# A change to a kernel

A Trainium2 kernel in raw Bass. Each change is traced through the code before it is run; then its result is given, and at the end why.

## The inputs

From the reference program:

~~~python
D_MODEL = 1024
BATCH = 1
SEQ = 128
DEPTH = 2
DEC_BATCH = 1
DEC_SEQ = 512
PAST_LEN = 128
GRID_W = 64
D_SSM = 1024
HEAD_DIM_SSM = 64
N_HEADS_SSM = D_SSM // HEAD_DIM_SSM
N_GROUPS_SSM = 4
D_STATE = 128
D_CONV = 5
SSD_CHUNK = 128
CONV_DIM = D_SSM + 2 * N_GROUPS_SSM * D_STATE
D_GMLP = 1024
N_GROUPS_GMLP = 8
GMLP_GROUP_DIM = D_GMLP // N_GROUPS_GMLP
GMLP_CHUNK = 128
IN_SIZES = (CONV_DIM, D_SSM, 2 * N_HEADS_SSM, D_GMLP, D_GMLP, D_GMLP, D_MODEL, D_MODEL)
D_IN = CONV_DIM + D_SSM + 2 * N_HEADS_SSM + 3 * D_GMLP + 2 * D_MODEL
EPS = 1e-6
kernel_name = 'hybrid_ssd_gmlp_diffusion_step'
_drawn_inputs = setup_inputs
def setup_inputs(seed: int = 0) -> dict:
    key = jax.random.key(seed)
    ks = jax.random.split(key, 24)
    nrm = jax.random.normal
    f32 = jnp.float32
    dt_lo = CONV_DIM + D_SSM
    dt_hi = dt_lo + 2 * N_HEADS_SSM
    w_in = nrm(ks[5], (DEPTH, D_MODEL, D_IN), f32) * D_MODEL ** -0.5
    w_in = w_in.at[:, :, dt_lo:dt_hi].multiply(0.1)
    dt_init = jnp.exp(jax.random.uniform(ks[8], (DEPTH, 2, N_HEADS_SSM), f32,
                                         np.log(1e-3), np.log(1e-1)))
    dt_bias = dt_init + jnp.log(-jnp.expm1(-dt_init))
    return {
        'x_prompt': nrm(ks[0], (BATCH, SEQ, D_MODEL), f32),
        'x_sample': nrm(ks[1], (DEC_BATCH, DEC_SEQ, D_MODEL), f32),
        'state_ssm': 0.5 * nrm(ks[2], (DEC_BATCH, DEPTH, 2, N_HEADS_SSM, HEAD_DIM_SSM, D_STATE), f32),
        'c': nrm(ks[3], (DEC_BATCH, D_MODEL), f32),
        'c_ctx': nrm(ks[4], (D_MODEL,), f32),
        'w_ada': nrm(ks[6], (DEPTH, D_MODEL, 3 * D_MODEL), f32) * 0.5 * D_MODEL ** -0.5,
        'b_ada': 0.01 * nrm(ks[7], (DEPTH, 3 * D_MODEL), f32),
        'norm_w': 1.0 + 0.1 * nrm(ks[9], (DEPTH, D_MODEL), f32),
        'w_in': w_in,
        'conv_w': nrm(ks[10], (DEPTH, D_CONV, CONV_DIM), f32) * D_CONV ** -0.5,
        'conv_b': 0.01 * nrm(ks[11], (DEPTH, CONV_DIM), f32),
        'dt_bias': dt_bias,
        'a_log': jnp.log(jax.random.uniform(ks[12], (DEPTH, 2, N_HEADS_SSM), f32, 1.0, 16.0)),
        'd_skip': 1.0 + 0.1 * nrm(ks[13], (DEPTH, N_HEADS_SSM), f32),
        'ssm_norm_w': 1.0 + 0.1 * nrm(ks[14], (DEPTH, D_SSM), f32),
        'w_out_m': nrm(ks[15], (DEPTH, D_SSM, D_MODEL), f32) * D_SSM ** -0.5,
        'sgu_ln_w': 1.0 + 0.1 * nrm(ks[16], (DEPTH, D_GMLP), f32),
        'sgu_ln_b': 0.1 * nrm(ks[17], (DEPTH, D_GMLP), f32),
        'w_sp': nrm(ks[18], (DEPTH, N_GROUPS_GMLP, GMLP_CHUNK, GMLP_CHUNK), f32) * GMLP_CHUNK ** -0.5,
        'b_sp': 1.0 + 0.1 * nrm(ks[19], (DEPTH, N_GROUPS_GMLP, GMLP_CHUNK), f32),
        'w_out_g': nrm(ks[20], (DEPTH, D_GMLP, D_MODEL), f32) * D_GMLP ** -0.5,
        'w_out': nrm(ks[21], (DEPTH, D_MODEL, D_MODEL), f32) * D_MODEL ** -0.5,
        'final_norm_w': 1.0 + 0.1 * nrm(ks[22], (D_MODEL,), f32),
    }
def setup_inputs(seed=0):
    import zlib
    import numpy as np
    out = dict(_drawn_inputs(seed))
    spreads = {}
    factors = {'conv_b': 2.886,
     'd_skip': 12.576,
     'sgu_ln_w': 5.518,
     'sgu_ln_b': 4.897,
     'b_sp': 5.325,
     'ssm_norm_w': 2.768}
    for name, (base, spread) in spreads.items():
        noise = np.random.default_rng([zlib.crc32(name.encode()), seed]).standard_normal(out[name].shape)
        drawn = base * np.exp(spread * noise) if base else spread * noise
        out[name] = __import__('jax').numpy.asarray(drawn.astype(out[name].dtype))
    for name, factor in factors.items():
        out[name] = (out[name] * factor).astype(out[name].dtype)
    return out
~~~

## The kernel

This version passes the check below. Parts that the changes do not touch are left out, as marked.

~~~python
from contextlib import ExitStack
import concourse.bass as bass
from concourse import mybir
P = 128
DEPTH, DM = 2, 1024
KC = DM // P
CTX, LAT = 128, 512
TOK = CTX + LAT
HALF = TOK // 2
GW, GH = 64, LAT // 64
NCH = TOK // P
NH, HD, NG = 16, 64, 4
# ... lines 13 to 16 left out
CW = CTX + PAD + LAT
LAT0 = CTX + PAD
RAW = CW + 2 * PAD
PITCH = (RAW + 7) // 8 * 8
# ... lines 21 to 30 left out
T_UZ, T_G, T_ZM, T_M, T_OUT = 24, 40, 56, 64, 80
GLM_AT = (T_M, T_M + 1) + tuple(T_M + 2 * j for j in range(2, 8))
OM_AT = (T_M + 2, T_M + 3) + tuple(T_M + 2 * j + 1 for j in range(2, 8))
RAWT = NRAW = 3
DTG = 4
WQ = 4
KS = [k + KC // 2 * half for k in range(KC // 2) for half in (0, 1)]
def accumulator_uses():
    uses, count, at = {}, [0, 0], 0
# ... lines 40 to 42 left out
    for L in range(DEPTH):
        for p in range(NT):
# ... lines 45 to 47 left out
                    first = t
                    take(t)
                    at = 1 - at
                uses[t] = uses[first]
                continue
# ... lines 53 to 62 stand in the diff
    if p in CONV_AT:
        return 1 + CONV_AT.index(p)
    if p in V_AT:
        return 17 + V_AT.index(p)
    if p >= T_OUT or p < T_G:
# ... lines 68 to 72 left out
    return 49 + 4 * ((p - T_G) // 2) + (p - T_G) % 2
# ... lines 74 to 95 left out
B_AT = [divmod(8 * T_G + 6 * b, 8) for b in range(NU + 2)]
B_AT = [(T_G - 2, 4), (T_G - 1, 8)] + [(p, k + 1) for p, k in B_AT[2:]]
# ... lines 98 to 102 left out
JOBS_FIRST = [(0, q, h) for h in (0, 1) for q in (1, 0)]
NF = len(JOBS_FIRST)
JOBS_LATER = [(0, 2, 0), (0, 2, 1)] + [(1, q, h) for q in (1, 0, 2) for h in (0, 1)]
# ... lines 106 to 129 left out
class Chain:
# ... lines 131 to 138 left out
    def link(self, ins):
        self.mark(ins)
        self.wait()
def build(nc, xT, wts, wada, cT, bada, normw, finalw, ssmw, convw, dtb, alog, dskip, lnw, lnb,
# ... lines 143 to 151 left out
        at = pos[0]
# ... lines 153 to 155 left out
    def place(name, shape, at, dt=F32):
# ... lines 157 to 185 left out
    xr = place("xr", [P, KC, TOK], r_x)
# ... lines 187 to 197 left out
    dts = place("dts", [P, KC, 2, 32], r_t + 28 * PITCH)
# ... lines 199 to 211 left out
    c_buf = [place(f"c_buf{i}", [P, TOK], r_c + i * TOK * 4) for i in range(5)]
    dtw = place("dtw", [P, KC, 32], r_c + TOK * 4)
# ... lines 214 to 240 left out
    mods = new("mods", [P, DEPTH * 3, 2, KC])
# ... lines 242 to 247 left out
    dtb_sb = new("dtb_sb", [P, DEPTH])
# ... lines 249 to 260 left out
    bsh = new("bsh", [P, RAWT + 1, 2])
    sel = new("sel", [P, 32])
    acc = [ctx.enter_context(nc.psum_tensor(f"acc{i}", [P, 2, 512], F32)) for i in range(2)]
    X = [ctx.enter_context(nc.psum_tensor(f"X{i}", [P, 512], F32)) for i in range(4)]
# ... lines 265 to 267 left out
    w_split, tile_done, w_go = sem("w_split"), sem("tile_done"), sem("w_go")
# ... lines 269 to 275 left out
    pre_in = [sem(f"pre_in{i}") for i in range(2 * NF)]
    row_mm, row_out, job_read = sem("row_mm"), sem("row_out"), sem("job_read")
    c_in, ct_ready, sc_ready = sem("c_in"), sem("ct_ready"), sem("sc_ready")
    sq_ready, sq_used, ssq_ready, stat_ready = sem("sq_ready"), sem("sq_used"), sem("ssq_ready"), sem("stat_ready")
    root_ready, rstd_ready, rbc_ready = sem("root_ready"), sem("rstd_ready"), sem("rbc_ready")
# ... lines 281 to 300 left out
    amul_ready, rs_ready = sem("amul_ready"), sem("rs_ready")
    phi_ready, plo_ready, sh_ready = sem("phi_ready"), sem("plo_ready"), sem("sh_ready")
    part_ready, part_out, sum_ready = sem("part_ready"), sem("part_out"), sem("sum_ready")
    dtrow_ready, raw_ready = sem("dtrow_ready"), sem("raw_ready")
# ... lines 305 to 309 left out
    xf_stored, xf_in = [sem("xf_stored0"), sem("xf_stored1")], [sem("xf_in0"), sem("xf_in1")]
    fin_ready, mga_in, fw_ready = sem("fin_ready"), sem("mga_in"), sem("fw_ready")
    mga_out = [sem("mga_out0"), sem("mga_out1")]
    s_act, s_dve, s_pool = sem("s_act"), sem("s_dve"), sem("s_pool")
    def ada_first(n):
# ... lines 315 to 320 stand in the diff
        return ap.bitcast(F32)
    def chunk_off(c):
        return 0 if c == 0 else LAT0 + P * (c - 1)
    def xcols(pair, c):
        return pair[1][:, 0:P] if c == 0 else pair[0][:, P * (c - 1):P * c]
    def sq_base(n):
        return 7 * n - max(n - 1, 0) // 2
    def evacuated(eng, t):
        eng.wait_ge(acc_free[ACC_USES[t][0]], ACC_USES[t][1] + 1)
    def raw_buf(p):
        return c_buf[2 if p in ("dt", 2) else 3]
    def halves(buf):
        return buf[:, 0:TOK].rearrange("p (b n) -> p b n", b=2)
    def store_y(eng, n):
        part, (k0, k1) = [(part, ks) for part in range(len(LAST)) for ks in LAST_KS[part]][n]
        rows = slice(P * LAST[part][0], P * LAST[part][1])
        eng.dma_start(yT[:, k0:k1, rows], xr[:, k0:k1, rows]).then_inc(out_done, 16)
    block = ctx.enter_context(nc.Block())
    @block.sync
    def _(sp):
        def weight(t, slot):
            L, p = divmod(t, NT)
            at = L * (N_TILES) + weight_at(p)
            dst, src = w_st[:, slot, :], wts[at, :, :]
            if p in V_AT:
                n, part = VKS * P, V_AT.index(p) % VT
                dst = dst.rearrange("p (t n) -> p t n", t=VT)
                src = wts[at - part:at - part + VT, :, n * part:n * (part + 1)].rearrange("t p n -> p t n")
            sp.dma_start(dst, src).then_inc(w_landed[slot], 16)
        def ada(n):
            if n >= 2:
                sp.wait_ge(ada_used, n - 1)
            L, q, hf = JOBS_LATER[n // 4]
            sp.dma_start(ada_st[:, n % 2, :, :], wada[L, q, hf, n % 4, :, :, :]).then_inc(ada_in[n % 2], 16)
        def dt_weight(L):
            sp.dma_start(dtw[:, :, :], wts[L * (N_TILES), :, :].rearrange("p (k n) -> p k n", n=P)[:, :, 0:32])\
                .then_inc(dtw_in, 16)
        def b_gather(L, g):
            sp.wait_ge(tile_done, L * NT + RAWT)
# ... lines 360 to 366 left out
        def x_gather(L, j):
# ... lines 368 to 376 left out
            sp.dma_start(xf_dram[:, j, 0:CTX], xo[:, j % 2, 0:CTX]).then_inc(xf_stored[j % 2], 16)
            sp.dma_start(xf_dram[:, j, CTX:TOK], xo[:, j % 2, LAT0:LAT0 + LAT]).then_inc(xf_stored[j % 2], 16)
        def load_consts():
            for dst, src in ((convw_sb, convw), (dtb_sb, dtb), (finalw_sb, finalw), (ssmw_sb, ssmw),
                             (dskip_sb, dskip), (lnw_sb, lnw)):
                dst = dst[0:32] if dst is dtb_sb else dst[:]
                sp.dma_start(dst, src).then_inc(consts_in, 16)
        sp.dma_start(c_sb[:, :, :], cT).then_inc(c_in, 16)
        sp.dma_start(xr[:, 0:KC // 2, :], xT[:, 0:KC // 2, :]).then_inc(x_half, 16)
        sp.dma_start(xr[:, KC // 2:KC, :], xT[:, KC // 2:KC, :]).then_inc(x_in, 16)
        sp.dma_start(bada_sb[:, :, :], bada).then_inc(norm_in, 16)
        sp.dma_start(normw_sb[:, :, :], normw).then_inc(norm_in, 16)
        sp.dma_start(ea[:, :], alog).then_inc(norm_in, 16)
        for n in range(4 * NF):
            L, q, hf = JOBS_FIRST[n // 4]
            sp.dma_start(ada_first(n), wada[L, q, hf, n % 4, :, :, :]).then_inc(pre_in[n // 2], 16)
# ... lines 393 to 399 stand in the diff
            sp.wait_ge(w_split, WQ * (t - 1))
            weight(t, t % 2)
            for g in BG_AT.get(p, ()):
                b_gather(L, g)
            if p in XG_AT:
                x_gather(L, XG_AT[p])
            if p == XG_LAST + 1:
                for half in xf_stored:
                    sp.wait_ge(half, 32 * KC // 2 * (L + 1))
# ... lines 409 to 411 left out
            j = (p - T_G - 5) // 2
            if 0 <= j < KC and p == T_G + 2 * j + 5:
                evacuated(sp, L * NT + T_G + 2 * j + 1)
                sp.dma_start(mga_dram[:, j, :], c_buf[(1, 4)[j % 2]][:, :]).then_inc(mga_out[j % 2], 16)
            if p == T_ZM + 1:
                sp.wait_ge(tile_done, L * NT + T_ZM)
                for half in xf_stored:
                    sp.wait_ge(half, 32 * KC // 2 * (L + 1))
                for i, k in enumerate((slice(0, KC // 2), slice(KC // 2, KC))):
                    sp.dma_start(xf[:, k, :], xf_dram[:, k, :]).then_inc(xf_in[i], 16)
            if p == T_ZM + 5:
                sp.wait_ge(tile_done, L * NT + T_ZM)
                for half in mga_out:
                    sp.wait_ge(half, 16 * KC // 2 * (L + 1))
                sp.dma_start(mga[:, :, :], mga_dram).then_inc(mga_in, 16)
            if L < DEPTH - 1 and p == T_OUT + 3:
                evacuated(sp, L * NT + OM_AT[KC - 1])
# ... lines 429 to 441 left out
    def _(pool):
        own = Chain(pool, s_pool)
# ... lines 444 to 457 left out
        def split(slot, landed, done):
            pool.wait_ge(w_landed[slot], landed)
            if done is not None:
                pool.wait_ge(tile_done, done)
                pool.sem_inc(w_go, 1)
# ... lines 463 to 485 left out
    def _(pe):
        mm = nc.tensor.matmul
        def acc_ready(t):
            at, n = ACC_USES[t]
            if n > 0:
                pe.wait_ge(acc_free[at], n)
        def v_tile(t, part, ready=None, hooks=()):
# ... lines 493 to 495 left out
            if part == 0:
                if j > 0:
                    pe.wait_ge(v_made, 2 * L + j)
                if ready is not None:
                    pe.wait_ge(hpre_ready, 8 * (ready[2] + 1))
            step = 0
            for i in range(VKS):
                k = VKS * part + i
                pe.wait_ge(w_split, WQ * t + 3 + i)
                if ready is not None:
                    for r in ready[0:2]:
                        pe.wait_ge(r, 8 * ready[2] + k + 1)
                for c, out in outs:
# ... lines 509 to 513 left out
                    if k == 0 and c == 0:
                        acc_ready(t)
                    for n, (w, x) in enumerate(((w_hi, h_hi), (w_lo, h_hi), (w_hi, h_lo))):
                        last = mm(out.rearrange("p (t n) -> p t n", t=VT), x[:, k, P * c:P * (c + 1)],
# ... lines 518 to 520 left out
                    if step == VKS * NCH:
                        last.then_inc(tile_done, 1)
# ... lines 523 to 525 left out
        def tile(t, hi, lo, ready=None, hooks=(), more=0, ks=KS):
            acc_ready(t)
            for n, k in enumerate(ks):
                last = chunk(t, k, hi, lo, ready, more)
                if n == KC - 1:
                    last.then_inc(tile_done, 1)
# ... lines 532 to 536 left out
        def chunk(t, k, hi, lo, ready=None, more=0):
            a, s, cols = acc_of(t), t % 2, slice(k * P, (k + 1) * P)
            split_in(t, k)
            for n, (w, x) in enumerate(((w_hi, hi), (w_lo, hi), (w_hi, lo))):
                if ready is not None and n != 1:
                    pe.wait_ge(ready[n // 2], 8 * ready[2] + k + 1)
                for hf in range(2):
                    n1 = HALF + hf * more
                    last = mm(a[:, hf, 0:n1], w[:, s, cols], x[:, k, hf * HALF:hf * HALF + n1],
# ... lines 546 to 582 stand in the diff
            sums = job_part[:, :, :].rearrange("p v (j b) -> p b v j", b=4)
            for b in range(4):
                last = mm(X[2][32 * b:32 * b + 32, 0:8].rearrange("p (v j) -> p v j", v=2), sel[:, :], sums[:, b, :, :],
                          start=True, stop=True)
            last.then_inc(ada_mm, 1)
        def keep_pace(n):
            for _ in range(n):
                mm(acc[0][:, 1, 0:2 * P], ident[:, :], tri[:, :, :].rearrange("p d n -> p (d n)"), start=True, stop=True)
# ... lines 591 to 600 stand in the diff
                    pe.wait_ge(pre_in[(at + k // 2) // 2], 32)
                last = mm(job_rows(n)[32 * j:32 * j + 32, :], scp[:, k, :], ada_first(at + k // 2)[:, k % 2, :],
                          start=(k < DTG), stop=(k >= DTG))
            if k == KC - 1:
# ... lines 605 to 614 stand in the diff
            pe.wait_ge(ssq_ready, n + 1)
            for c in range(NCH):
                last = mm(X[0][:, c:c + 1], ssq[:, P * c:P * (c + 1)], ones[:, 0:1], start=True, stop=True)
            last.then_inc(stat_ready, 1)
        def stat_part(n):
            pe.wait_ge(ssq_ready, n + 1)
            for c in range(NCH):
                last = mm(X[0][:, c:c + 1], ssq[:, P * c:P * (c + 1)], ones[:, 0:1], start=True, stop=True)
            last.then_inc(part_ready, 1)
        def stat_last(n):
            pe.wait_ge(part_out, n // 2)
            pe.wait_ge(sq_ready, 8 * n + KC)
            for c in range(NCH):
                last = mm(X[0][:, 8 + c:9 + c], c_buf[3][:, P * c:P * (c + 1)], ones[:, 0:1], start=True, stop=True)
            last.then_inc(stat_ready, 1)
        def last_tiles(t, hi, lo):
            for part, (c0, c1) in enumerate(LAST):
                rows = slice(P * c0, P * c1)
                for j in range(2):
                    a, s = acc_of(t + j), (t + j) % 2
                    if part == 0:
                        acc_ready(t + j)
                    for at, k in enumerate(KS):
                        if part == 0:
                            split_in(t + j, k)
                        cols = slice(k * P, (k + 1) * P)
                        for n, (w, x) in enumerate(((w_hi, hi), (w_lo, hi), (w_hi, lo))):
                            last = mm(a[:, part, 0:P * (c1 - c0)], w[:, s, cols], x[:, k, rows],
# ... lines 643 to 649 left out
                    last.then_inc((last_half, tile_done)[part], 1)
# ... lines 651 to 654 left out
        def first_sums(part):
            pe.wait_ge(ssq_ready, 2 * DEPTH + 1 + part)
            for c in range(*LAST[part]):
                mm(X[3 * part][:, c:c + 1], ssq[:, P * c:P * (c + 1)], ones[:, 0:1],
# ... lines 659 to 665 left out
        def last_bc(part):
# ... lines 667 to 671 left out
            last.then_inc(rbc_ready, 1)
        def stat_bc(n):
# ... lines 674 to 676 left out
            last.then_inc(rbc_ready, 1)
        def dt_transposes(L):
            pe.wait_ge(dtrow_ready, L + 1)
            for c in range(NCH):
                last = mm(X[2][:, 32 * c:32 * (c + 1)], c_buf[0][:, P * c:P * (c + 1)], sel[:, :],
                          start=True, stop=True)
            if L == 0:
                for v in range(2):
                    last = mm(X[2][:, 32 * (NCH + v):32 * (NCH + v + 1)], bsh[:, RAWT, v:v + 1].broadcast_to([P, P]),
                              sel[:, :], start=True, stop=True)
            last.then_inc(tmT_ready, 1)
            if L == 0:
                pe.wait_ge(diag_ready, 1)
                mm(X[3][:, 0:32 * DEPTH], ones[0:32, :], ea_diag[:, :, :].rearrange("p l h -> p (l h)"),
                   start=True, stop=True).then_inc(ea_mm, 1)
# ... lines 692 to 754 left out
        def pbb_products(L):
            pe.wait_ge(wsp_in, 48 * (L + 1))
            pe.wait_ge(v_made, 2 * (L + 1))
            for i in range(2):
                last = mm(X[i][:, :], ones[:, :], wsp_sb[:, 4 * i:4 * i + 4, :].rearrange("p g n -> p (g n)"),
                          start=True, stop=True)
            last.then_inc(pbb_mm, 1)
        def spatial(L, g):
# ... lines 763 to 767 left out
            for c in range(NCH):
                last = mm(xcols((X[0], X[1]), c), v_tok[:, g, c, :], wsp_sb[:, g, :],
# ... lines 770 to 774 left out
        first_mm(0, range(DTG))
        stat_mm(0)
        first_mm(0, range(DTG, KC))
        keep_pace(2)
        stat_bc(0)
        first_mm(1, range(DTG))
        first_tp(0)
        keep_pace(2)
        first_mm(1, range(DTG, KC))
        keep_pace(2)
        first_tp(1)
        dt_part(0, 0)
        for L in range(DEPTH):
# ... lines 788 to 797 left out
            else:
                pe.wait_ge(sh_ready, 2 * L)
                tile(T0, p_hi, p_lo, ready=(phi_ready, plo_ready, L - 1), more=2,
                     hooks=[(4, lambda: stat_last(2 * L)), (6, lambda: stat_bc(2 * L))])
# ... lines 802 to 808 stand in the diff
                raw_rows = L > 0 and p < RAWT
                rows, more = ((p_hi, p_lo), 2) if raw_rows else (h, 0)
                ready = (hhi_ready, h_ready, L) if L > 0 and RAWT <= p < RAWT + 3 else None
                if p in V_AT:
                    v_tile(T0 + p, V_AT.index(p) % VT, hooks=hooks, ready=ready)
                else:
                    tile(T0 + p, *rows, ready=ready, hooks=hooks, more=more)
                if p == CUMS_AT:
                    dt_cums2(L)
            for j in range(8):
                p = T_G + 2 * j
                tile(T0 + p, *h, hooks=within(p))
                tile(T0 + p + 1, yg_hi, yg_lo, ready=(yghi_ready, yg_ready, L) if j == 0 else None,
# ... lines 822 to 824 left out
            for p in range(T_M, T_OUT):
                if p in GLM_AT:
                    tile(T0 + p, *h, hooks=[(5, lambda: stat_mm(2 * L + 1))] if p == GLM_AT[1] else [])
                else:
                    tile(T0 + p, ym_hi, ym_lo, ready=(ymhi_ready, ym_ready, L) if p == OM_AT[0] else None,
# ... lines 830 to 832 left out
            for j in range(8):
# ... lines 834 to 837 left out
                tile(T0 + T_OUT + j, mh_hi, mh_lo, ready=(mhi_ready, mh_ready, L) if j == 0 else None,
# ... lines 839 to 844 left out
    def _(act):
        own = Chain(act, s_act)
        A = nc.scalar.activation
        def free(t, ins):
            ins.then_inc(acc_free[ACC_USES[t][0]], 1)
        def pieces(a, dst_ctx, dst_lat, L):
            n0 = (HALF - CTX) // GW
# ... lines 852 to 855 left out
            return [(dst_ctx, a[:, 0, 0:CTX]),
                    (lat[:, 0:n0, :], a[:, 0, CTX:HALF].rearrange("p (r w) -> p r w", w=GW)),
                    (lat[:, n0:GH, :], a[:, 1, 0:HALF].rearrange("p (r w) -> p r w", w=GW))]
        def root(n):
            if n % 2 == 1 or n == 0:
                act.wait_ge(stat_ready, n + 1)
                A(rst[:, 0, :], X[0][:, 0:NCH], ACT.Sqrt, scale=1.0 / DM, bias=eps_sb[:, 0:1]).then_inc(root_ready, 1)
            else:
                act.wait_ge(sum_ready, n // 2)
                A(rst[:, 0, :], rst[:, 0, :], ACT.Sqrt, scale=1.0 / DM, bias=eps_sb[:, 0:1]).then_inc(root_ready, 1)
        def part_copy(n):
            act.wait_ge(part_ready, n // 2)
            A(rst[:, 0, :], X[0][:, 0:NCH], ACT.Copy).then_inc(part_out, 1)
        def rs_copy(n):
            act.wait_ge(rbc_ready, n + 1)
            A(c_buf[4][:, CTX:TOK], X[0][:, :], ACT.Copy)
            A(c_buf[4][:, 0:CTX], X[1][:, 0:P], ACT.Copy).then_inc(rs_ready, 1)
        def warm_root():
            own.link(A(warm[:, :], eps_sb[:, :], ACT.Sqrt))
        def square(n, k, src):
# ... lines 876 to 879 left out
            A(c_buf[2 + k % 2][:, :], src, ACT.Square).then_inc(sq_ready, 1)
        def final_weight(k, rows):
            A(xr[:, k, rows], xr[:, k, rows], ACT.Copy, scale=finalw_sb[:, k:k + 1]).then_inc(fw_ready, 1)
        act.wait_ge(c_in, 16)
        A(sc[:, 0, :, :], c_sb[:, :, :], ACT.Tanh, scale=0.5).then_inc(ct_ready, 1)
        def row_copy(n):
# ... lines 886 to 888 left out
            A(ada_row[:, n % 2, :], job_rows(n), ACT.Copy).then_inc(row_out, 1)
        act.wait_ge(x_half, 16)
        for k in range(KC):
            if k == KC // 2:
                act.wait_ge(x_in, 16)
            square(0, k, xr[:, k, :])
# ... lines 895 to 900 stand in the diff
            def h_high(k):
                act.wait_ge(hpre_ready, 8 * L + k + 1)
                for v, cols in ((0, slice(0, CTX)), (1, slice(CTX, TOK))):
                    last = A(h_hi[:, k, cols], h_pre[:, k, cols], ACT.Identity, bias=mods[:, 3 * L, v, k:k + 1])
# ... lines 905 to 911 left out
            def raw_row(i):
                r = raw[:, i % 2, :]
                return r[:, PAD:PAD + CTX], r[:, PAD + LAT0:PAD + LAT0 + LAT]
            dt_row = c_buf[0][:, 0:CTX], c_buf[0][:, CTX:TOK]
            if L == 0:
                act.wait_ge(job_read, 2)
# ... lines 918 to 921 left out
                row_copy(2)
                row_copy(3)
                act.wait_ge(job_read, NF)
                for k in range(KC // 2, KC):
# ... lines 926 to 936 stand in the diff
                h_high(0)
                act.wait_ge(pads_ready, L + 1)
                def raw_conv(p):
                    evacuated(act, T0 + p)
                    for n, (dst, src) in enumerate(pieces(halves(raw_buf(p)), *raw_row(p), L)):
                        last = A(dst, src, ACT.Identity, bias=bsh[:, p, min(n, 1):min(n, 1) + 1])
                    last.then_inc(raw_ready, 1)
                raw_conv(0)
                evacuated(act, ("dt", L))
                for n, (dst, src) in enumerate(pieces(halves(raw_buf("dt")), *dt_row, L)):
                    last = A(dst, src, ACT.Identity, bias=bsh[:, RAWT, min(n, 1):min(n, 1) + 1])
                last.then_inc(dtrow_ready, 1)
                for k in range(1, KC):
                    h_high(k)
            def a_copies(a):
# ... lines 952 to 954 left out
                cols = slice(g * GC, (g + 1) * GC)
                if c == 0:
                    if g > 0 or L > 0:
                        act.wait_ge(st_stored, 32 * (NG * L + g))
                    A(ctx_st[:, :], X[3][:, :], ACT.Copy).then_inc(s_out, 1)
# ... lines 960 to 963 left out
                else:
                    if c < NCH - 1:
                        last = A(states[2 * c][:, cols], X[3][:, 0:GC], ACT.Copy)
                    if c > 1:
                        last = A(states[2 * (c - 2) + 1][:, cols], X[3][:, GC:2 * GC], ACT.Copy)
                    last.then_inc(s_out, 1)
            def b_store(g):
                act.wait_ge(conv_done, NCONV * L + 1 + g)
                act.dma_start(bs_dram[g, 0, :, :], bc[:, g, 0:CTX]).then_inc(bs_stored[g], 16)
                act.dma_start(bs_dram[g, 1:NCH, :, :].rearrange("c p n -> p c n"),
                              bc[:, g, LAT0:LAT0 + LAT].rearrange("p (c n) -> p c n", n=P)).then_inc(bs_stored[g], 16)
            def x_store(j):
                act.wait_ge(conv_done, NCONV * L + 9 + j)
                act.dma_start(xs_dram[j, 0, :, :], xo[:, j % 2, 0:CTX]).then_inc(xs_stored[j % 2], 16)
# ... lines 978 to 989 left out
            for p in range(T_UZ):
                t = T0 + p
                if L == 0 or p >= RAWT:
                    act.wait_ge(tile_done, t + 1)
# ... lines 994 to 1028 left out
                if i == 7:
# ... lines 1030 to 1035 left out
                    for rows in (slice(0, NH), slice(64, 64 + NH)):
                        A(c_buf[4][rows, :], cum_t[rows, :], ACT.Exp).then_inc(exr_ready, 1)
                    act.wait_ge(exr_ready, 2 * (L + 1))
                    for d in range(2):
                        act.dma_start(ex_dram[L, :, d, :, :], c_buf[4][64 * d:64 * d + NH, :]).then_inc(ex_stored, 16)
# ... lines 1041 to 1067 left out
            for what, n in order_act():
# ... lines 1069 to 1072 left out
                elif what == "root":
                    act.wait_ge(vvar, L + 1)
                    A(rv[:, :, :], mv[:, :, 1:2], ACT.Sqrt, bias=eps_sb[:, 0:1]).then_inc(vroot, 1)
                elif what == "yghi":
                    act.wait_ge(ya_ready, 8 * L + n + 1)
                    A(yg_hi[:, n, :], c_buf[4][:, :], ACT.Copy).then_inc(yghi_ready, 1)
                elif what == "uz":
                    t = T0 + T_UZ + n
                    act.wait_ge(tile_done, t + 1)
# ... lines 1082 to 1085 left out
                    else:
                        if n > 1:
                            evacuated(act, t - 2)
                        A(halves(c_buf[0]), acc_of(t)[:, :, 0:HALF], ACT.Tanh, scale=0.5).then_inc(zt_ready, 1)
# ... lines 1090 to 1097 left out
                elif what == "glg":
                    t = T0 + T_G + 2 * n
                    act.wait_ge(tile_done, t + 1)
                    evacuated(act, t - 1)
                    free(t, A(halves(c_buf[0]), acc_of(t)[:, :, 0:HALF], ACT.Tanh, scale=0.5))
                else:
# ... lines 1104 to 1109 left out
                    if n < NU:
# ... lines 1111 to 1114 left out
                        for h in range(HPG):
                            j = HPG * g + h
                            last = A(dmat[:, n % 2, h, :], cum_bc[n % 2][:, 0, h, :], ACT.Identity,
                                     bias=ncf[:, c, j:j + 1])
                            last = A(cum_bc[n % 2][:, 1, h, :], cum_bc[n % 2][:, 1, h, :], ACT.Identity,
                                     bias=ebs[:, c, j:j + 1])
# ... lines 1121 to 1131 left out
            for j in range(8):
                t = T0 + T_ZM + j
                act.wait_ge(tile_done, t + 1)
                evacuated(act, t - 1)
                A(halves(c_buf[0]), acc_of(t)[:, :, 0:HALF], ACT.Tanh, scale=0.5).then_inc(zt_ready, 1)
                act.wait_ge(y2_ready, 8 * L + j + 1)
                square(2 * L + 1, j, c_buf[1][:, :])
                A(ym_hi[:, j, :], c_buf[1][:, :], ACT.Copy, scale=ssmw_sb[:, L, j:j + 1]).then_inc(ymhi_ready, 1)
            act.dma_start(xr[:, :, :], xT if L == 0 else x_mid).then_inc(x_in, 16)
            def merge_hi(k):
                act.wait_ge(mg_ready, 8 * L + k + 1)
                A(mh_hi[:, k, :], mg[:, k, :], ACT.Copy).then_inc(mhi_ready, 1)
            for j in range(8):
                t = T0 + GLM_AT[j]
                act.wait_ge(tile_done, t + 1)
# ... lines 1147 to 1156 left out
                if j == 1:
                    act.wait_ge(rbc_ready, 2 * L + 2)
                    A(c_buf[2][:, CTX:TOK], X[0][:, :], ACT.Copy, scale=0.5)
                    A(c_buf[2][:, 0:CTX], X[1][:, 0:P], ACT.Copy, scale=0.5).then_inc(ry_ready, 1)
# ... lines 1161 to 1163 left out
            for j in range(8):
                if L == DEPTH - 1 and j == 7:
                    continue
                if L == DEPTH - 1 and j == 6:
                    act.wait_ge(sq_used, sq_base(2 * DEPTH) + KC - 2)
                    for part, (c0, c1) in enumerate(LAST):
                        rows = slice(P * c0, P * c1)
                        for i in range(2):
                            n = 2 * part + i
                            act.wait_ge(last_out, n + 1)
                            A(c_buf[2 + i][:, rows], xr[:, j + i, rows], ACT.Square).then_inc(sq_ready, 1)
# ... lines 1175 to 1190 left out
                if L < DEPTH - 1:
# ... lines 1192 to 1195 left out
                    if j == 6:
                        act.wait_ge(job_read, 10)
                        A(p_hi[:, :, TOK:TOK + 2], mods[:, 3 * (L + 1), :, :].rearrange("p v k -> p k v"), ACT.Copy)\
                            .then_inc(sh_ready, 1)
            if L < DEPTH - 1:
                act.dma_start(x_mid, xr[:, :, :]).then_inc(x_stored, 16)
    @block.vector
    def _(dve):
        own = Chain(dve, s_dve)
        TT, STT, TS = nc.vector.tensor_tensor, nc.vector.scalar_tensor_tensor, nc.vector.tensor_scalar
        def free(t, ins):
            ins.then_inc(acc_free[ACC_USES[t][0]], 1)
# ... lines 1208 to 1231 left out
        def column_sums(job):
            dve.wait_ge(ada_used, 4 * job)
            turned = ada_acc[1 - job % 2][:, :, :].rearrange("p v n -> p (v n)")
            own.link(nc.vector.transpose(turned, ada_acc[job % 2][:, :, :].rearrange("p v n -> p (v n)")))
            if job > 1:
                dve.wait_ge(ada_mm, NF + job - 1)
            nc.vector.tensor_reduce(job_part[:, :, :], turned.rearrange("p (v b r) -> p v b r", v=2, r=32), AXX, ALU.add)\
                .then_inc(sums_made, 1)
        def job_out(n):
# ... lines 1241 to 1247 stand in the diff
            if q == 1 and (n < NF or hf == 1):
                k0, k1 = (4 * hf, 4 * hf + 4) if n < NF else (0, KC)
                STT(out=amul[:, L, :, k0:k1], in0=mods[:, 3 * L + 1, :, k0:k1], scalar=1.0,
                    in1=normw_sb[:, L, k0:k1].unsqueeze(1).broadcast_to([P, 2, k1 - k0]),
                    op0=ALU.add, op1=ALU.mult).then_inc(amul_ready, 1)
                dve.wait_ge(amul_ready, hf + 1 if n < NF else 3)
        def add_square(n, k):
            dve.wait_ge(sq_ready, 8 * n + k + 1)
            src = c_buf[2 + k % 2][:, :]
# ... lines 1257 to 1268 left out
        for at in (32, 64):
            own.mark(nc.vector.memset(dtb_sb[at:2 * at, :], 0.0))
        own.mark(nc.vector.memset(scp[:, :, :], 0.0))
        dve.wait_ge(ct_ready, 1)
        own.link(STT(out=sc[:, 1, :, :], in0=sc[:, 0, :, :], scalar=1.0, in1=c_sb[:, :, :], op0=ALU.add, op1=ALU.mult))
        own.link(TS(sc[:, 1, :, :], sc[:, 1, :, :], 0.5, None, ALU.mult))
# ... lines 1275 to 1280 left out
        def dt_scaled(L, k0, k1):
            dve.wait_ge(dtw_in, 16 * (L + 1))
            for v in range(2):
                last = TT(dts[:, k0:k1, v, :], dtw[:, k0:k1, :], per_head(amul[:, L, v, k0:k1], 32), ALU.mult)
            last.then_inc(dts_ready, (k1 - k0) // DTG)
        for L in range(DEPTH):
            T0 = L * NT
            for at in (0, PAD + CTX, RAW - PAD):
# ... lines 1289 to 1294 stand in the diff
                    last = STT(out=h_lo[:, k, cols], in0=h_pre[:, k, cols], scalar=mods[:, 3 * L, v, k:k + 1],
                               in1=f(h_hi[:, k, cols]), op0=ALU.add, op1=ALU.subtract)
                last.then_inc(h_ready, 1)
            def before(k):
                for v, cols, r in SEG:
                    last = STT(out=h_pre[:, k, cols], in0=xr[:, k, cols], scalar=amul[:, L, v, k:k + 1],
                               in1=r, op0=ALU.mult, op1=ALU.mult)
                last.then_inc(hpre_ready, 1)
            def unscaled(p):
# ... lines 1304 to 1306 left out
                else:
                    dve.wait_ge(tile_done, t + 1)
                cols = acc_of(t)[:, 1, HALF:HALF + 2]
                if p == "dt":
                    TS(bsh[:, RAWT, :], cols, dtb_sb[:, L:L + 1], None, ALU.add)
                else:
                    nc.vector.tensor_copy(bsh[:, p, :], cols)
                if p == 1:
                    dve.wait_ge(raw_ready, NRAW * (L - 1) + 1)
                if p == 2:
                    dve.wait_ge(dtrow_ready, L + 1)
# ... lines 1318 to 1323 stand in the diff
                        dve.wait_ge(ea_ready, 1)
                        for d in range(DEPTH):
                            last = TS(ea_diag[:, d, :], ident[0:32, 0:32], ea[:, d:d + 1], None, ALU.mult)
                        last.then_inc(diag_ready, 1)
# ... lines 1328 to 1332 left out
                    job_out(2 * half + 1)
# ... lines 1334 to 1337 left out
                own.link(TS(convw_sb[:, :, :, :], convw_sb[:, :, :, :], 0.5, None, ALU.mult))
            else:
                dve.wait_ge(stat_ready, 2 * L + 1)
                dve.wait_ge(part_out, L)
# ... lines 1342 to 1348 stand in the diff
                    before(k)
                unscaled("dt")
                for k in range(5, KC):
                    before(k)
# ... lines 1353 to 1359 left out
            def dt_abs():
                dve.wait_ge(tmT_ready, L + 1)
                sums = X[2][:, 0:32 * NCH].rearrange("p (c h) -> p c h", h=32)
                if L == 0:
                    own.link(TT(dtv, sums, per_head(rst[:, 1, :], 32), ALU.mult))
                    TT(dtv[:, 0, :], dtv[:, 0, :], X[2][:, 32 * NCH:32 * (NCH + 1)], ALU.add)
                    own.link(TT(dtv[:, 1:NCH, :], dtv[:, 1:NCH, :], X[2][:, 32 * (NCH + 1):32 * (NCH + 2)]
                                .unsqueeze(1).broadcast_to([P, NCH - 1, 32]), ALU.add))
                else:
                    own.link(nc.vector.tensor_copy(dtv, sums))
# ... lines 1370 to 1375 left out
            def dt_finish():
                dve.wait_ge(dtl_ready, L + 1)
                own.link(nc.vector.reciprocal(u, u))
                own.link(TT(e, e, u, ALU.mult))
                own.link(TT(lu, lu, e, ALU.subtract))
                own.link(STT(out=tm[:, :, 0:32], in0=dtv, scalar=0.0, in1=lu, op0=ALU.max, op1=ALU.add))
# ... lines 1382 to 1557 left out
            for what, n in order_dve():
# ... lines 1559 to 1598 left out
                elif what == "yglo":
                    dve.wait_ge(yghi_ready, 8 * L + n + 1)
                    TT(yg_lo[:, n, :], c_buf[4][:, :], f(yg_hi[:, n, :]), ALU.subtract).then_inc(yg_ready, 1)
                elif what == "og":
                    t = T0 + T_G + 2 * n + 1
                    evacuated(dve, t - 1)
                    dve.wait_ge(tile_done, t + 1)
# ... lines 1606 to 1663 left out
            for j in range(8):
# ... lines 1665 to 1671 left out
                dve.wait_ge(tile_done, t + 1)
# ... lines 1673 to 1687 left out
            for j in range(8):
# ... lines 1689 to 1691 left out
                dve.wait_ge(tile_done, t + 1)
# ... lines 1693 to 1734 left out
        def last_add(part):
# ... lines 1736 to 1738 left out
            TT(ssq[:, rows], ssq[:, rows], c_buf[2][:, rows], ALU.add).then_inc(ssq_ready, 1)
        for j in range(2):
            dve.wait_ge(last_half, j + 1)
            last_evac(j, 0, 0, slice(0, CTX))
            last_evac(j, 1, 0, slice(CTX, 3 * P)).then_inc(last_out, 1)
# ... lines 1744 to 1746 left out
        dve.wait_ge(tile_done, t + 1)
        last_evac(0, 1, 1, slice(3 * P, TOK)).then_inc(last_out, 1)
        dve.wait_ge(rbc_ready, 2 * DEPTH + 1)
# ... lines 1750 to 1753 left out
        dve.wait_ge(tile_done, t + 2)
        last_evac(1, 1, 1, slice(3 * P, TOK)).then_inc(last_out, 1)
# ... lines 1756 to 1758 left out
        dve.wait_ge(rbc_ready, 2 * DEPTH + 2)
# ... lines 1760 to 1769 left out
        L, _, n = w.shape
# ... lines 1771 to 1813 left out
~~~

## The check

Each version is built for the chip and then run in the instruction-level simulator with its race detector on. The run must end, and the outputs must be finite and agree with the reference within bounds. A version can fail by a data race, a semaphore race, a deadlock, NaN or inf, wrong values, a read of memory that it has not written, or a refusal by the build. The simulator fills memory that was never written with NaN and refuses most reads of bytes that still belong to an earlier tile.

## Change 1, to the kernel above

~~~diff
--- before.py
+++ after.py
@@ -53,10 +53,9 @@
             take(t)
             if not any(V_AT[i] < p < V_AT[i + VT - 1] for i in range(0, len(V_AT), VT)):
                 at = 1 - at
-            if p == 0:
+            if p == 0 and L > 0:
                 take(("dt", L))
-                if L > 0:
-                    at = 1 - at
+                at = 1 - at
     return uses
 ACC_USES = accumulator_uses()
 def weight_at(p):
@@ -315,6 +314,10 @@
         return ada_pre[:, n, :, :] if n < 4 * NF - 1 else ada_st[:, 0, :, :]
     def job_rows(n):
         return acc[n][:, 0, :] if n < 2 else X[2][:, :]
+    DT_FIRST = (X[3][:, 0:HALF], X[1][:, 0:HALF], X[1][:, HALF:HALF + 2])
+    def dt_sums(L):
+        a = acc_of(("dt", L)) if L > 0 else None
+        return (a[:, 0, 0:HALF], a[:, 1, 0:HALF], a[:, 1, HALF:HALF + 2]) if L > 0 else DT_FIRST
     def acc_of(t):
         return acc[ACC_USES[t][0]]
     def f(ap):
@@ -393,7 +396,8 @@
             if n == 7:
                 dt_weight(0)
                 weight(0, 0)
-        weight(1, 1)
+            if n == 11:
+                weight(1, 1)
         load_consts()
         for t in range(2, DEPTH * NT):
             L, p = divmod(t, NT)
@@ -546,37 +550,47 @@
                               start=(k == 0 and n == 0), stop=(k == KC - 1 and n == 2))
             return last
         def dt_part(L, half):
-            a = acc_of(("dt", L))
-            if half == 0:
+            sums = dt_sums(L)
+            if half == 0 and L > 0:
                 acc_ready(("dt", L))
             pe.wait_ge(dts_ready, 2 * L + half + 1)
             for hf, at, n, v in ((0, 0, CTX, 0), (0, CTX, HALF - CTX, 1), (1, 0, HALF, 1)):
                 for j in range(DTG):
                     k = DTG * half + j
-                    mm(a[32 * j:32 * j + 32, hf, at:at + n], dts[:, k, v, :], xr[:, k, hf * HALF + at:hf * HALF + at + n],
+                    mm(sums[hf][32 * j:32 * j + 32, at:at + n], dts[:, k, v, :], xr[:, k, hf * HALF + at:hf * HALF + at + n],
                        start=(half == 0 and at == 0), stop=(half == 1 and hf == 0 and at > 0))
         def dt_shift(L):
-            a = acc_of(("dt", L))
+            sums = dt_sums(L)
             for k in range(KC):
                 j = k % DTG
-                last = mm(a[32 * j:32 * j + 32, 1, HALF:HALF + 2], dtw[:, k, :], mods[:, 3 * L, :, k],
+                last = mm(sums[2][32 * j:32 * j + 32, :], dtw[:, k, :], mods[:, 3 * L, :, k],
                           start=False, stop=(k >= DTG))
             last.then_inc(dt_done, 1)
         def opening(hi, lo):
             ready = (hhi_ready, h_ready, 0)
             for k in range(KC // 2):
+                if k == 2:
+                    first_mm(2)
+                if k == 3:
+                    first_tp(2)
                 chunk(0, k, hi, lo, ready)
-                if k == 1:
-                    first_mm(2)
-            first_tp(2)
-            first_mm(3)
+            acc_ready(1)
+            chunk(1, 0, hi, lo)
+            chunk(1, 1, hi, lo)
+            first_mm(3, range(DTG))
+            chunk(1, 2, hi, lo)
+            first_mm(3, range(DTG, KC))
+            chunk(1, 3, hi, lo)
             first_tp(3)
             dt_part(0, 1)
             pe.wait_ge(job_read, NF)
             dt_shift(0)
-            for k in range(KC // 2, KC):
-                last = chunk(0, k, hi, lo, ready)
-            last.then_inc(tile_done, 1)
+            for t in range(2):
+                for k in range(KC // 2, KC):
+                    last = chunk(t, k, hi, lo, ready)
+                    if (t, k) == (1, 5):
+                        dt_transposes(0)
+                last.then_inc(tile_done, 1)
         def job_mm(n):
             pe.wait_ge(sums_made, n)
             pe.wait_ge(job_read, NF + n - 1)
@@ -591,10 +605,8 @@
         def first_mm(n, ks=range(KC)):
             pe.wait_ge(sc_ready, 1)
             at = 4 * n
-            if n == 2:
-                pe.wait_ge(job_read, 1)
-            if n == 3:
-                pe.wait_ge(row_out, 3)
+            if n >= 2:
+                pe.wait_ge(job_read, n)
             for k in ks:
                 j = k % DTG
                 if j == 0:
@@ -605,10 +617,10 @@
                 last.then_inc(row_mm, 1)
         def first_tp(n):
             pe.wait_ge(row_out, n + 1)
-            if n > 1:
+            if n > 0:
                 pe.wait_ge(job_read, n)
             for j in range(4):
-                last = mm(X[min(2 + n, 3)][:, 0:8].rearrange("p (v j) -> p j v", v=2)[:, j, :],
+                last = mm(X[2][:, 0:8].rearrange("p (v j) -> p j v", v=2)[:, j, :],
                           ada_row[:, n % 2, P * j:P * (j + 1)], sel[:, 0:2], start=True, stop=True)
             last.then_inc(ada_mm, 1)
         def stat_mm(n):
@@ -802,7 +814,7 @@
                 for half in range(2):
                     dt_part(L, half)
                 dt_shift(L)
-            for p in range(1, T_G):
+            for p in range(1 if L > 0 else 2, T_G):
                 hooks = within(p)
                 if p == 1:
                     hooks = [(6, lambda: dt_transposes(L))]
@@ -895,6 +907,8 @@
         warm_root()
         root(0)
         row_copy(0)
+        act.wait_ge(rbc_ready, 1)
+        A(c_buf[4][:, 0:CTX], X[1][:, 0:P], ACT.Copy).then_inc(rs_ready, 1)
         row_copy(1)
         for L in range(DEPTH):
             T0 = L * NT
@@ -926,11 +940,11 @@
                     h_high(k)
                 act.wait_ge(consts_in, 16 * 6)
                 act.wait_ge(dt_done, 1)
-                a = acc_of(("dt", 0))
-                own.link(A(bsh[:, RAWT, :], a[:, 1, HALF:HALF + 2], ACT.Identity, bias=dtb_sb[:, 0:1]))
-                free(("dt", 0), A(halves(c_buf[0]), a[:, :, 0:HALF], ACT.Copy))
-                evacuated(act, ("dt", 0))
-                act.sem_inc(dtrow_ready, 1)
+                sums = dt_sums(0)
+                A(bsh[:, RAWT, :], sums[2], ACT.Identity, bias=dtb_sb[:, 0:1])
+                for hf in range(2):
+                    last = A(c_buf[0][:, hf * HALF:(hf + 1) * HALF], sums[hf], ACT.Copy)
+                last.then_inc(dtrow_ready, 1)
             else:
                 root(2 * L)
                 rs_copy(2 * L)
@@ -1241,7 +1255,7 @@
             L, q, hf = (JOBS_FIRST + JOBS_LATER)[n]
             dve.wait_ge(ada_mm, n + 1)
             cols = slice(4 * hf, 4 * hf + 4)
-            total = X[min(2 + n, 3) if n < NF else 2][:, 0:8].rearrange("p (v j) -> p v j", v=2)
+            total = X[2][:, 0:8].rearrange("p (v j) -> p v j", v=2)
             TT(mods[:, 3 * L + q, :, cols], total,
                bada_sb[:, 3 * L + q, cols].unsqueeze(1).broadcast_to([P, 2, 4]), ALU.add).then_inc(job_read, 1)
             dve.wait_ge(job_read, n + 1)
@@ -1289,6 +1303,8 @@
                 last = nc.vector.memset(raw[:, :, at:at + PAD], 0.0)
             last.then_inc(pads_ready, 1)
             SEG = ((0, slice(0, CTX), X[1][:, 0:CTX]), (1, slice(CTX, TOK), X[0][:, 0:LAT]))
+            if L == 0:
+                SEG = ((0, slice(0, CTX), c_buf[4][:, 0:CTX]), SEG[1])
             def h_low(k):
                 dve.wait_ge(hhi_ready, 8 * L + k + 1)
                 for v, cols, r in SEG:
@@ -1318,6 +1334,7 @@
                 free(t, TT(halves(raw_buf(p)), acc_of(t)[:, :, 0:HALF], halves(c_buf[4]), ALU.mult))
             if L == 0:
                 dve.wait_ge(rbc_ready, 1)
+                dve.wait_ge(rs_ready, 1)
                 for half in range(2):
                     k0 = KC // 2 * half
                     if half == 1:
@@ -1342,7 +1359,7 @@
                 TT(rst[:, 0, :], rst[:, 0, :], X[0][:, 8:8 + NCH], ALU.add).then_inc(sum_ready, 1)
                 rstd(2 * L)
                 dve.wait_ge(rbc_ready, 2 * L + 1)
-                dve.wait_ge(rs_ready, L)
+                dve.wait_ge(rs_ready, L + 1)
                 before(0)
                 unscaled(0)
                 for k in range(1, 5):
~~~

### Trace

1. Hunks in order.
- `accumulator_uses`: `("dt", 0)` takes no slot; L > 0 is unchanged.
- `DT_FIRST`, `dt_sums`: layer 0 dt sums move from acc[1] to X[3][:, 0:320], X[1][:, 0:320] and X[1][:, 320:322].
- sync: `weight(1, 1)` is issued after ada piece 11.
- `dt_part`, `dt_shift`: destinations through `sums`.
- `opening`: interleaves tiles 0 and 1, jobs 2 and 3, and `dt_transposes(0)`.
- `first_mm`, `first_tp`, `job_out`: waits on `job_read`; all totals go to X[2][:, 0:8].
- PE loop starts at p = 2 for L = 0.
- act: copies X[1][:, 0:128] to c_buf[4] and increments `rs_ready`; dt evacuation reads the new sums.
- dve: SEG reads c_buf[4]; waits on `rs_ready` become 1 and L + 1.

2. Accumulator counts. Before, tile 0 was (acc 0, use 0), dt (acc 1, use 0), tile 1 (acc 1, use 1). Now tile 1 is (acc 1, use 0), and `at` has the same parity, since the old L = 0 branch did not flip it. The removed `free(("dt", 0), ...)` matches the removed use, so tile 3 waits for one release of acc 1, tile 1's. At L = 1 the take and flip are as before. Printed uses of `evacuated(act, ("dt", L))` lie in the L > 0 branch. Counts agree.

3. Could chunk(1, 0) overwrite job 1's rows in acc[1][:, 0, :]? `acc_ready(1)` now waits for nothing. Before `opening`, `first_tp(1)` does `pe.wait_ge(row_out, 2)`, so `row_copy(1)` has read them. `keep_pace` writes only acc[0] bank 1 and runs before `opening`. That line closes it.

4. X[1] handover. `stat_bc(0)` writes X[1][:, 0:128]; the broadcast is then read by act. PE later starts the dt sums there in `dt_part(0, 0)`. It waits `dts_ready` 1, which DVE posts from `dt_scaled`, behind `dve.wait_ge(rs_ready, 1)`. The act copy carries that increment, so it has finished. DVE's layer 0 `before` reads c_buf[4] instead of X[1], so no DVE read of X[1] meets PE there. X[0] is still read by DVE, and no dt matmul touches it.

5. Written bits. In X[3] quadrant j, at = 0 starts with `start=True` and clears the bank for that quadrant; at = 128 (192 columns) has start false and finds clear bits, so it overwrites. X[1] quadrant j: the 320 columns start true, half 1 accumulates. Columns 320:322 are first written by `dt_shift` with start false: clear bits at k < 4 overwrite, k = 4..7 accumulate. Could another start=True land in X[1] or X[3] between half 0 and half 1? Between them PE writes X[2] (jobs 2 and 3), acc[0] and acc[1]. The job totals left X[3] for X[2]. The sums survive.

6. X[2] sequence. `first_tp(0)` writes the totals; `first_tp(1)` waits `job_read` 1; `first_mm(2)` waits 2; `first_tp(2)` waits `row_out` 3 and `job_read` 2; `first_mm(3)` waits 3, covering both job 2's rows and its totals; `first_tp(3)` waits `row_out` 4 and `job_read` 3. `dt_transposes(0)` comes after `pe.wait_ge(job_read, NF)`, that is 4, with row 3 already copied out. Each rewrite has its reader behind a wait. The dropped `row_out` 3 wait of `first_mm(3)` is implied by `first_tp(2)`.

7. Circular waits. Act: root(0), row_copy(0), wait `rbc_ready` 1, copy, row_copy(1). PE reaches `stat_bc(0)` without needing row_out, as `first_tp(0)` comes after it; the rstd chain needs only root(0), already issued. In `opening`, `first_tp(2)` before chunk(0, 3) needs row_copy(2). Act's early h_high calls need hpre from DVE, not later PE work. Lines 918-921, 1328-1332 and 1334-1337 are left out; in the earlier order `first_tp(2)` followed chunks 0..3, so the h_low values for k < 4 had to precede job_out(2). Moving it earlier adds no demand on them. `first_mm(3)` needs job_out(2), which needs only `ada_mm` 3. No cycle in printed lines.

8. Tile 1 chunks before tile 0 ends. chunk(1, 0..3) needs weight slot 1 split by Pool. The first two splits appear meant for `done` None, but lines 444-457 and 463-485 are left out, so whether Pool splits tile 1 before anything that needs tile_done 1 cannot be read. h rows 0..3 are ready through chunks 0..3 of tile 0; rows 4..7 are waited for through `ready`. Quarters follow KS pairs (k, k+4), so tile 1's k = 0..3 may need all four quarters. Nothing printed makes these depend on tile_done.

9. Early `weight(1, 1)`. Its destination w_st slot 1 had no wait before either, and its predecessor ada DMAs were not ordered with it, so an alias with ada_pre would already be unordered. `pre_in` counts remain 32 per pair. Reuse of ada_st[:, 0] by later `ada(0)` has its ordering in left-out lines; tile_done 1 still follows `first_mm(3)`, as before.

10. Transposes. PE after chunk(1, 5) waits `dtrow_ready` 1. Act posts it on the second sums copy, after h_high(4..7), the constants and `dt_done`. ScalarE is strict FIFO, so the bsh write and the first copy precede it; `rs_copy` uses the same form. The removed link had no later act reader of bsh there. Thus PE's read of c_buf[0] and bsh, and its write of X[3][:, 0:64] over the dt sums, follow act's reads. `dt_done` comes from `dt_shift`, already issued. `diag_ready` comes from DVE half 1 before job_out(3).

11. Loop removal. At L = 0, p = 1 carried only the `dt_transposes` hook, since `hooks` was replaced. tile_done increments stay tile 0 then tile 1, both inside `opening`; `last` at (1, 7) is a chunk. The dt_cums2 call would be lost only if CUMS_AT were 1; its value is left out, and it must follow DVE and act work on the transposes.

12. c_buf[4] at L = 0. Act writes columns 0:128 and DVE reads them up to before(7), behind `rs_ready` 1. Printed later writers of c_buf[4] (Exp at i == 7, `rs_copy` at L = 1) follow tile completions, which need hpre of all k. Whether another early buffer overlays r_c + 10240 lies in left-out placements. The inputs at partition 0 with two SBUF tensors start in one quadrant. At L = 1 `rs_ready` reaches 2 and the wait is 2; the old value 1 would have been short, and is replaced.

13. Operands: X[1][:, 320:322] ends at byte 1288 of 2048; the dt outputs use quadrants 0, 32, 64, 96; act reads fp32 PSUM and writes SBUF. All legal.

14. No printed line fails. The riskiest new access is the dt sum written over the broadcast in X[1], closed by `dve.wait_ge(rs_ready, 1)` ahead of `dts_ready`. What remains is unseen: Pool's order for tile 1 and the overlays of c_buf[4]. The forecast is a pass.

Verdict before the run: it passes the check (chance of passing: 79 in 100).

### Result

The version passed the check.

## Why change 1 passed

A near version failed with a data race:

~~~text
PsumBankConflict: PSUM bank conflict (core 0): PE WRITE(X1) and the earlier DVE READ(X1) both use PSUM bank 5, partitions 0-31, and nothing orders them: the earlier instruction is DVE instruction #28 and engine PE is only synchronized with DVE instructions through #27.
[cut]
~~~

From that version to this one:

~~~diff
--- before.py
+++ after.py
@@ -315,5 +315,5 @@
     def job_rows(n):
         return acc[n][:, 0, :] if n < 2 else X[2][:, :]
-    DT_FIRST = (X[3][:, 0:HALF], X[1][:, P:P + HALF], X[1][:, P + HALF:P + HALF + 2])
+    DT_FIRST = (X[3][:, 0:HALF], X[1][:, 0:HALF], X[1][:, HALF:HALF + 2])
     def dt_sums(L):
         a = acc_of(("dt", L)) if L > 0 else None
@@ -908,4 +908,6 @@
         root(0)
         row_copy(0)
+        act.wait_ge(rbc_ready, 1)
+        A(c_buf[4][:, 0:CTX], X[1][:, 0:P], ACT.Copy).then_inc(rs_ready, 1)
         row_copy(1)
         for L in range(DEPTH):
@@ -1302,4 +1304,6 @@
             last.then_inc(pads_ready, 1)
             SEG = ((0, slice(0, CTX), X[1][:, 0:CTX]), (1, slice(CTX, TOK), X[0][:, 0:LAT]))
+            if L == 0:
+                SEG = ((0, slice(0, CTX), c_buf[4][:, 0:CTX]), SEG[1])
             def h_low(k):
                 dve.wait_ge(hhi_ready, 8 * L + k + 1)
@@ -1331,4 +1335,5 @@
             if L == 0:
                 dve.wait_ge(rbc_ready, 1)
+                dve.wait_ge(rs_ready, 1)
                 for half in range(2):
                     k0 = KC // 2 * half
@@ -1355,5 +1360,5 @@
                 rstd(2 * L)
                 dve.wait_ge(rbc_ready, 2 * L + 1)
-                dve.wait_ge(rs_ready, L)
+                dve.wait_ge(rs_ready, L + 1)
                 before(0)
                 unscaled(0)
~~~

The easiest break is the layer 0 dt sums sharing PSUM bank X[1] with the broadcast of the root factor. `stat_bc(0)` fills X[1][:, 0:128]. `dt_part(0, 0)` then writes X[1] once `dts_ready` reaches 1.

In the near version SEG still handed `X[1][:, 0:CTX]` to `before(k)`, and the sums started at column 128. The columns were disjoint but the bank was the same. The message names bank 5, partitions 0-31, with DVE #28 reading and PE ordered only through #27. Likely #27 is the `dt_scaled` instruction that carries `dts_ready`, and #28 a `before` read issued after it. The rule is the PSUM page's and the message's: guard by bank and quadrant, not by address.

Here ScalarE copies the columns into `c_buf[4][:, 0:CTX]` with `.then_inc(rs_ready, 1)`, and layer 0's SEG reads that copy. DVE's `dve.wait_ge(rs_ready, 1)` stands before the loop over halves, so `dts_ready` also carries the end of ScalarE's read to PE. No reader is left in the bank, so the sums may start at column 0. The extra increment is matched by `rs_ready, L + 1` in layer 1. The result is the simulator's; no run on a chip is shown.

The trace in hindsight. The forecast was right. Step 4 decided it: the copy, its semaphore and the moved DVE read clear X[1] before `dts_ready` lets PE write; step 12 recounts `rs_ready` as 2 against a wait of 2, correctly. Step 7 overstates one point: `job_out(2)` "needs only `ada_mm` 3". That is its own wait, but by the step's own inference the `h_low` calls for k < 4 stand ahead of it on DVE. They need nothing later from PE, so no cycle follows. Steps 7, 8, 9, 11 and 12 left doubts on unprinted lines: Pool's order for tile 1, the place of `ada_st` reuse, `CUMS_AT`, and overlays of `c_buf[4]`. The pass settles them for the simulator only.

To carry over. When a matmul result moves into a PSUM bank that still holds another value, list every engine that still reads that bank in those quadrants, at any column, and find the wait that puts each read before the write. If a copy adds an increment to a shared semaphore, recount its later waits.
